# A change to a kernel

A Trainium2 kernel in raw Bass. Each change is traced through the code before it is run; then its result is given, and at the end why.

## The inputs

From the reference program:

~~~python
D_MODEL = 1024
BATCH = 1
SEQ = 512
DEPTH = 1
HEAD_DIM = 64
MIX_TOTAL_HEADS = D_MODEL // HEAD_DIM
N_ATTN_HEADS = MIX_TOTAL_HEADS // 2
N_MIX_GROUPS = MIX_TOTAL_HEADS - N_ATTN_HEADS
GQA_GROUP = 4
N_KV_HEADS = N_ATTN_HEADS // GQA_GROUP
ATTN_WIDTH = N_ATTN_HEADS * HEAD_DIM
MIX_WIDTH = N_MIX_GROUPS * HEAD_DIM
KV_WIDTH = N_KV_HEADS * HEAD_DIM
N_GATES = 3
IN_COLS = ATTN_WIDTH + 6 * KV_WIDTH + N_GATES * N_ATTN_HEADS + 2 * MIX_WIDTH
CMP_BLOCK = 32
CMP_STRIDE = 16
CMP_HIDDEN = 256
SEL_BLOCK = 64
SEL_TOPN = 16
SEL_Q_BLOCK = 64
WINDOW = 512
Q_BLOCK = 128
CHUNK = 128
D_FF = 4 * D_MODEL
ROPE_THETA = 10000.0
EPS = 1e-6
FORCE_SCORE = 1e9
kernel_name = "hymba_nsa_gmlp_hybrid_block"
_drawn_inputs = setup_inputs
def setup_inputs(seed: int = 0) -> dict:
    key = jax.random.key(seed)
    ks = jax.random.split(key, 16)
    L = DEPTH
    nrm = jax.random.normal
    x = nrm(ks[0], (BATCH, SEQ, D_MODEL), jnp.float32)
    g_mix_norm = 1.0 + 0.02 * nrm(ks[1], (L, D_MODEL), jnp.float32)
    w_in = nrm(ks[2], (L, D_MODEL, IN_COLS), jnp.float32) * D_MODEL ** -0.5
    g_q = 1.0 + 0.02 * nrm(ks[3], (L, HEAD_DIM), jnp.float32)
    g_k = 1.0 + 0.02 * nrm(ks[4], (L, 3, HEAD_DIM), jnp.float32)
    cmp_pe = 0.5 * nrm(ks[5], (L, 2, CMP_BLOCK, HEAD_DIM), jnp.float32)
    cmp_w1 = nrm(ks[6], (L, 2, CMP_BLOCK * HEAD_DIM, CMP_HIDDEN), jnp.float32) * (CMP_BLOCK * HEAD_DIM) ** -0.5
    cmp_w2 = nrm(ks[7], (L, 2, CMP_HIDDEN, HEAD_DIM), jnp.float32) * CMP_HIDDEN ** -0.5
    g_sgu = 1.0 + 0.02 * nrm(ks[8], (L, N_MIX_GROUPS, HEAD_DIM), jnp.float32)
    sp_w = nrm(ks[9], (L, N_MIX_GROUPS, CHUNK, CHUNK), jnp.float32) * CHUNK ** -0.5
    sp_b = 1.0 + 0.1 * nrm(ks[10], (L, N_MIX_GROUPS, CHUNK), jnp.float32)
    g_out = 1.0 + 0.02 * nrm(ks[11], (L, D_MODEL), jnp.float32)
    w_out = nrm(ks[12], (L, D_MODEL, D_MODEL), jnp.float32) * D_MODEL ** -0.5
    g_ffn_norm = 1.0 + 0.02 * nrm(ks[13], (L, D_MODEL), jnp.float32)
    w_ff1 = nrm(ks[14], (L, D_MODEL, D_FF), jnp.float32) * D_MODEL ** -0.5
    w_ff2 = nrm(ks[15], (L, D_FF, D_MODEL), jnp.float32) * D_FF ** -0.5
    return {"x": x, "g_mix_norm": g_mix_norm, "w_in": w_in, "g_q": g_q, "g_k": g_k,
            "cmp_pe": cmp_pe, "cmp_w1": cmp_w1, "cmp_w2": cmp_w2, "g_sgu": g_sgu,
            "sp_w": sp_w, "sp_b": sp_b, "g_out": g_out, "w_out": w_out,
            "g_ffn_norm": g_ffn_norm, "w_ff1": w_ff1, "w_ff2": w_ff2}
def setup_inputs(seed=0):
    import zlib
    import numpy as np
    out = dict(_drawn_inputs(seed))
    spreads = {}
    factors = {'g_mix_norm': 3.178,
     'g_q': 8.0,
     'g_k': 8.0,
     'g_sgu': 8.0,
     'g_out': 3.666,
     'g_ffn_norm': 3.625}
    for name, (base, spread) in spreads.items():
        noise = np.random.default_rng([zlib.crc32(name.encode()), seed]).standard_normal(out[name].shape)
        drawn = base * np.exp(spread * noise) if base else spread * noise
        out[name] = __import__('jax').numpy.asarray(drawn.astype(out[name].dtype))
    for name, factor in factors.items():
        out[name] = (out[name] * factor).astype(out[name].dtype)
    return out
~~~

## The kernel

This version passes the check below. Parts that the changes do not touch are left out, as marked.

~~~python
from contextlib import ExitStack
import concourse.bass as bass
from concourse import mybir
F32 = mybir.dt.float32
F32R = mybir.dt.float32r
BF16 = mybir.dt.bfloat16
ALU = mybir.AluOpType
ACT = mybir.ActivationFunctionType
AX = mybir.AxisListType
P = 128
SEQ, D = 512, 1024
NT = SEQ // P
NK = D // P
HD = 64
HALF = HD // 2
NH, NKV = 8, 2
GQA = NH // NKV
AW = NH * HD
NG = 8
NB = 2
CMP_STRIDE, CMP_BLOCK, CMP_HID = 16, 32, 256
NC = (SEQ - CMP_BLOCK) // CMP_STRIDE + 1
NCP = 32
# ... lines 24 to 28 left out
SCALE = HD ** -0.5
UW = 1024
RAW = 4
HL = 6
FR = 4
CW = 3 * NH + 2 * P
K_ORDER = [4, 5, 6, 7, 0, 1, 2, 3]
STREAM = ([("split", g, u) for g in ["A", "B", "C", "E"] for u in range(4)]
# ... lines 37 to 41 left out
SPLITS = [i for i, s in enumerate(STREAM) if s[0] == "split"]
NS = len(SPLITS)
NW = NS - 8
SPLIT_NO = {STREAM[i][1:]: n for n, i in enumerate(SPLITS)}
assert len(STREAM) % RAW == 0 and NF % FR == 0 and FR == RAW and (NS - FR) % HL == 0
NORMS = ([("x", t) for t in range(NT)] + [("mix", t) for t in range(NT)]
# ... lines 48 to 68 stand in the diff
for _s in SEQUENCE:
    for _i in range(0 if _s[0] in NOT_FILLS else FILLS.get(_s[0], 1)):
        FILL[(*_s, _i)] = len(FILL)
FILL_KEY = list(FILL)
OUTS = [s for s in SEQUENCE if s[0] in NOT_FILLS]
OUT = {s: i for i, s in enumerate(OUTS)}
# ... lines 75 to 77 left out
STEPS = [(t, h, b) for t in range(NT) for h in range(NH) for b in range(NB)]
NV = len(STEPS)
LEAD = 2
# ... lines 81 to 97 stand in the diff
ADD_NO = {k: n for n, k in enumerate(ADDS)}
def hybrid_block(nc, x, w512, w_c, cmp_w1, cmp_w2, cmp_pe, sp_w, sp_b, g_rows, g_heads, g_sgu,
                 g_kc, rope, w_ff1, w_ff2, y):
    ctx = ExitStack()
    with ctx:
        top = [nc.sbuf_base]
        def at(name, shape, dt, offset):
            return nc.alloc_sbuf_tensor_at(name, shape, dt, offset=offset)
# ... lines 106 to 116 left out
        w_hi_sb = sb("w_hi_sb", [P, HL, UW], F32R)
        w_lo_sb = sb("w_lo_sb", [P, HL, UW], F32R)
        o_ht = [area(NK * SEQ * 4), area(NK * SEQ * 4)]
        ht_hi = at("ht_hi", [P, NK, SEQ], F32R, o_ht[0])
        ht_lo = at("ht_lo", [P, NK, SEQ], F32R, o_ht[1])
        o_x = area(NT * D * 4)
        xs = at("xs", [P, NT, D], F32, o_x)
        o_o = area(NT * D * 4)
        o_sb = at("o_sb", [P, NT, D], F32, o_o)
        eps_sb = sb("eps_sb", [P, 1])
        ident = sb("ident", [P, P])
# ... lines 128 to 132 left out
        glog = sb("glog", [P, NT, 3 * NH])
        ssq = sb("ssq", [P, len(NORMS)])
        rstd = sb("rstd", [P, len(NORMS)])
# ... lines 136 to 146 left out
        qT = sb("qT", [P, NH, SEQ], F32R)
        kT = sb("kT", [P, NB, NKV, 2, SEQ], F32R)
# ... lines 149 to 152 left out
        t1 = at("t1", [P, 512], F32, o_t)
        t2 = at("t2", [P, 512], F32, o_t + 2048)
# ... lines 155 to 171 left out
        par = at("par", [P, 2, NKV, SEQ // 2], F32, o_x)
        blk = at("blk", [P, 2, 16, NKV, NC], F32, o_x + 4096)
# ... lines 174 to 179 stand in the diff
        vblk = at("vblk", [P, NKV, GQA * HD], F32, o_t + 12288)
        kn = at("kn", [NKV * NCP, 2, HD], F32, o_t + 14336)
# ... lines 182 to 185 left out
        ps = ctx.enter_context(nc.psum_tensor("ps", [P, 8, 512], F32))
# ... lines 187 to 189 left out
        w_hi, w_lo = sem("w_hi"), sem("w_lo")
        w_used = sem("w_used")
        cw_used = sem("cw_used")
        x_in = [sem(f"x_in{t}") for t in range(NT)]
# ... lines 194 to 200 left out
        ht_half, ht_done = sem("ht_half"), sem("ht_done")
        filled = sem("filled")
        free = [sem(f"free{b}") for b in range(4)]
        out_done, out_evac = sem("out_done"), sem("out_evac")
        h_ssq, h_sum, h_root, h_step = [sem(f"h_{k}") for k in ("ssq", "sum", "root", "step")]
        rot, st_hi, st_lo = sem("rot"), sem("st_hi"), sem("st_lo")
        blk_done = sem("blk_done")
        zv_sq, zv_sum, zv_norm = sem("zv_sq"), sem("zv_sum"), sem("zv_norm")
        sv_done, mixed = sem("sv_done"), sem("mixed")
# ... lines 210 to 219 left out
        job_done, added = sem("job_done"), sem("added")
# ... lines 221 to 226 left out
        def slot_w(n, halves, size=512):
            return halves[:, n % HL, 0:2 * size].rearrange("p (k n) -> p k n", k=2)
        def three(pe, out, l_hi, l_lo, r_hi, r_lo, start, stop):
            pe.matmul(out, l_hi, r_hi, start=start, stop=False)
            pe.matmul(out, l_hi, r_lo, start=False, stop=False)
            return pe.matmul(out, l_lo, r_hi, start=False, stop=stop)
        def fill_bank(j):
            return 4 + j % 4
        def wait_free(eng, j):
            key = FILL_KEY[j]
            if key[0] in ("x", "mixT"):
                eng.wait_ge(ht_done, HTN["x" if key[0] == "x" else "mix", key[1], key[2]] + 1)
            elif key[0] == "cmpO":
                eng.wait_ge(co_done, key[1] + 1)
            else:
                eng.wait_ge(free[j % 4], sum(FILL_KEY[i][0] not in ("x", "mixT", "cmpO")
                                             for i in range(j % 4, j + 1, 4)))
        def wait_bank(eng, j):
            if j >= 4:
                wait_free(eng, j - 4)
        def wait_fill(eng, j):
            eng.wait_ge(filled, j + 1)
# ... lines 249 to 362 left out
        def stat(m, kind, t, n=1):
# ... lines 364 to 367 left out
        def halves_of(kind, t, i, fill):
            k0 = {"x": 4 * i, "ffn": 4 * i, "mix": 4, "attn": 0}[kind]
            src = ps[:, fill, :].rearrange("p (k s) -> p k s", k=4)
            cut = (slice(None), slice(k0, k0 + 4), slice(t * P, t * P + P))
            return src, ht_hi[cut], ht_lo[cut]
# ... lines 373 to 379 stand in the diff
            return stack[:, m % 2, :, :, :].rearrange("p h e d -> p (h e d)").rearrange(
                "p (c w e d) -> p c w e d", c=NB * NKV, w=2, e=2)[:, :, w, :, :]
# ... lines 382 to 387 left out
        def _(act):
            def hi(n, width=UW):
                i = SPLITS[n]
                act.wait_ge(raw_in[i % RAW], 16 * (i // RAW + 1))
                if n >= HL:
                    wait_used(act, n - HL)
                act.activation(w_hi_sb[:, n % HL, 0:width], raw[:, i % RAW, 0:width], ACT.Copy
                               ).then_inc(w_hi, 1)
            def norm_sum(kind, t, scratch):
                j = NORM[kind, t]
                if j:
                    act.wait_ge(n_ssq, j)
                act.activation(scratch, norm_src(kind, t), ACT.Square, accum_out=stat(ssq, kind, t)
                               ).then_inc(n_ssq, 1)
            def norm_root(kind, t, n=1):
                act.wait_ge(n_ssq, NORM[kind, t + n - 1] + 1)
# ... lines 404 to 428 stand in the diff
                n = NH if which == 0 else NB * NKV
                act.activation(hrs[:, which, t, 0:n], hss[:, which, t, 0:n], ACT.Sqrt,
                               bias=eps_sb[:, :], scale=1.0 / HD).then_inc(h_root, 1)
            def evac_q(t):
                o = OUT["out", "A", t]
                wait_out(act, ("out", "A", t))
                act.activation(o_sb[:, t, AW:], ps[:, o % 4, :], ACT.Square).then_inc(h_ssq, 1)
                act.activation(o_sb[:, t, 0:AW], ps[:, o % 4, :], ACT.Copy).then_inc(out_evac, 1)
            def evac_kv(t):
                o = OUT["out", "B", t]
                src = ps[:, o % 4, :].rearrange("p (b w n) -> p b w n", b=NB, w=2)
                wait_out(act, ("out", "B", t))
                if t >= 2:
                    act.wait_ge(h_sum, NT + t - 1)
                act.activation(sqk[:, t % 2, :].rearrange("p (b n) -> p b n", b=NB), src[:, :, 0, :],
                               ACT.Square).then_inc(h_ssq, 1)
                act.activation(zk[:, t, :].rearrange("p (b n) -> p b n", b=NB), src[:, :, 0, :], ACT.Copy)
                act.activation(v_sb[:, t, :, :], src[:, :, 1, :], ACT.Copy).then_inc(out_evac, 1)
            def stack_hi(m):
# ... lines 448 to 453 left out
                else:
                    act.activation(kstack(m, 0).bitcast(F32R), k_dup(), ACT.Copy).then_inc(st_hi, 1)
            def fill_evac(key, i, dst, scale=1.0):
                j = FILL[(*key, i)]
                wait_fill(act, j)
                act.activation(dst, ps[:, fill_bank(j), :].rearrange("p (h s) -> p h s", h=dst.shape[1]),
                               ACT.Copy, scale=scale).then_inc(free[j % 4], 1)
# ... lines 461 to 506 stand in the diff
            stack_hi(6)
            stats_root(1, 3)
            def evac_cmp_in(kv):
                o = OUT["cmp_in", kv]
                wait_out(act, ("cmp_in", kv))
                for g in range(NKV):
                    for odd in range(2):
                        last = act.activation(par[HD * odd:HD * odd + HD, kv, g, :],
                                              ps[HD * g:HD * g + HD, o % 4, odd::2], ACT.Copy)
                last.then_inc(out_evac, 1)
# ... lines 517 to 522 stand in the diff
            k_evac(2)
            def evac_gelu(g, t):
                o = OUT["out", g, t]
                wait_out(act, ("out", g, t))
                dst = o_sb[:, t, 0:AW] if g == "E" else o_sb[:, t, AW:]
                act.activation(dst, ps[:, o % 4, :], ACT.Gelu_apprx_tanh).then_inc(out_evac, 1)
# ... lines 529 to 533 left out
            def evac_hid_t(kv):
# ... lines 535 to 538 left out
                for half in range(2):
                    rows = src[:, half, 0:NKV * NC].rearrange("p (g n) -> p g n", g=NKV)
                    if kv == 0:
                        last = act.activation(hid_k[:, half, :, 0:NC], rows, ACT.Copy)
                    else:
# ... lines 544 to 561 stand in the diff
            act.activation(ksq[:, :], ps[0:NKV * NCP, fill_bank(j), 0:HD], ACT.Square,
                           accum_out=ksum[0:NKV * NCP, 0:1]).then_inc(kc_sq, 1)
# ... lines 564 to 575 stand in the diff
            evac_gelu("D", 0)
            j = FILL["kcmpT", 0]
            wait_fill(act, j)
            for e in range(2):
                rows = slice(HD * e, HD * e + HD)
                last = act.activation(kcT[rows, :, e, :], ps[rows, fill_bank(j), 0:NKV * NCP].rearrange(
                    "p (g n) -> p g n", g=NKV), ACT.Copy, scale=gkc_sb[rows, :])
            last.then_inc(free[j % 4], 1)
# ... lines 584 to 590 stand in the diff
            evac_gelu("D", 2)
# ... lines 592 to 598 stand in the diff
                wait_fill(act, j)
                act.activation(pcT[:, 4 * i:4 * i + 4, :], ps[:, fill_bank(j), :].rearrange("p (i s) -> p i s", i=4),
                               ACT.Copy).then_inc(free[j % 4], 1)
            def c_evac(i):
                j = FILL["cmpO", i, 0]
# ... lines 604 to 623 stand in the diff
                act.wait_ge(s_max, v + 1)
                if v >= 3:
                    act.wait_ge(pt_done, v - 2)
                elif v == 2:
                    act.wait_ge(filled, FILL["cmpPT", 1, 0] + 1)
                act.activation(p_sb[:, v % 3, 0:n], ps[:, v % SBANKS, 0:n], ACT.Exp, bias=nmax[:, v:v + 1],
                               accum_out=psum_p[:, t, h, b:b + 1]).then_inc(p_done, 1)
            def pt(v):
                n = P * (STEPS[v][0] + 1)
                act.wait_ge(pt_done, v + 1)
                if v >= 3:
# ... lines 635 to 649 stand in the diff
                    hi(25)
# ... lines 651 to 659 left out
                if s == 54:
                    norm_root("attn", 2)
                if s in (46, 56):
# ... lines 663 to 673 stand in the diff
            def f_hi(slot, count, used=None):
# ... lines 675 to 714 left out
        def _(dve):
            def lo(n, width=UW):
                i = SPLITS[n]
                dve.wait_ge(w_hi, n + 1)
                dve.tensor_tensor(w_lo_sb[:, n % HL, 0:width], raw[:, i % RAW, 0:width],
                                  w_hi_sb[:, n % HL, 0:width].bitcast(F32), ALU.subtract).then_inc(w_lo, 1)
# ... lines 721 to 748 left out
            def ht_lo_evac(kind, t, i):
                n = HTN[kind, t, i]
# ... lines 751 to 767 stand in the diff
                steps[0] += 1
# ... lines 769 to 781 left out
            def rotate(m):
                z, _, n = heads(m)
                w, t = m // NT, m % NT
                dve.wait_ge(h_root, m + 1)
                r = hrs[:, w, t, 0:n]
                link(dve.reciprocal(r, r))
                wait_evac(m)
                link(dve.tensor_tensor(z, z, bc(r.unsqueeze(2), [P, n, HD]), ALU.mult))
                if w == 0:
                    link(dve.tensor_tensor(z, z, bc(gh_sb[:, 0:1, :], [P, n, HD]), ALU.mult))
                else:
                    z4 = z.rearrange("p (b g) d -> p b g d", b=NB)
                    link(dve.tensor_tensor(z4, z4, bc(gh_sb[:, 1:3, :].unsqueeze(2), [P, NB, NKV, HD]), ALU.mult))
                if m:
                    dve.wait_ge(st_lo, m)
                a = t1[:, 0:n * HD].rearrange("p (h d) -> p h d", d=HD)
                b = t2[:, 0:n * HD].rearrange("p (h d) -> p h d", d=HD)
                dve.tensor_tensor(a, z, bc(rope_sb[:, t, 0:1, :], [P, n, HD]), ALU.mult)
                dve.tensor_tensor(b[:, :, 0:HALF], z[:, :, HALF:], bc(rope_sb[:, t, 1:2, 0:HALF], [P, n, HALF]), ALU.mult)
                link(dve.tensor_tensor(b[:, :, HALF:], z[:, :, 0:HALF], bc(rope_sb[:, t, 1:2, HALF:], [P, n, HALF]), ALU.mult))
                dve.tensor_tensor(a, a, b, ALU.add).then_inc(rot, 1)
# ... lines 803 to 805 left out
            def stack_lo(m):
                dve.wait_ge(st_hi, m + 1)
                if m < NT:
                    s = stack[:, m % 2]
                    dve.tensor_tensor(s[:, :, 1, :].bitcast(F32R), t1[:, :].rearrange("p (h d) -> p h d", h=NH),
                                      s[:, :, 0, :], ALU.subtract).then_inc(st_lo, 1)
# ... lines 812 to 870 stand in the diff
                    src = par[:, kv, :, :].rearrange("p g (n e) -> p e g n", e=8)[:, :, :, half:half + NC]
                    pe = pe_sb[:, kv, 8 * half:8 * half + 8]
                    last = dve.tensor_tensor(blk[:, kv, 8 * half:8 * half + 8, :, :], src,
                                             bc(pe.unsqueeze(2).unsqueeze(3), [P, 8, NKV, NC]), ALU.add)
# ... lines 875 to 887 stand in the diff
            dve.wait_ge(kc_rstd, 1)
            j = FILL["kcmp", 0]
            dve.tensor_scalar(kn[:, :, :], bc(ps[0:R, fill_bank(j), 0:HD].unsqueeze(1), [R, 2, HD]),
                              ksum[0:R, 1:2], None, ALU.mult).then_inc(free[j % 4], 1)
# ... lines 892 to 894 left out
            for g in range(NKV):
                for r in range(GQA):
                    last = dve.tensor_copy(vblk[NCP * r:NCP * r + NCP, g, r * HD:r * HD + HD],
# ... lines 898 to 901 left out
            for t in range(NT):
                z = o_sb[:, t, 0:AW].rearrange("p (h d) -> p h d", h=NG)
                dve.tensor_tensor(z, z, bc(hrs[:, 2, t, :].unsqueeze(2), [P, NG, HD]), ALU.mult).then_inc(h_step, 1)
                steps[0] += 1
# ... lines 906 to 913 stand in the diff
                j = FILL["cs", i, 0]
# ... lines 915 to 917 left out
                dve.tensor_tensor(dst, src, bc(cmp_mask[:, 2 * i:2 * i + 2, :].unsqueeze(2), [P, 2, NH, NCP]),
                                  ALU.add).then_inc(free[j % 4], 1)
# ... lines 920 to 932 left out
            for i in range(4):
                j = FILL["sp", i, 0]
                wait_fill(dve, j)
                for g in (2 * i, 2 * i + 1):
                    src = ps[:, fill_bank(j), (g % 2) * 256:(g % 2) * 256 + 256].rearrange("p (c d) -> p c d", c=NT)
                    last = dve.tensor_scalar(o_sb[:, :, g * HD:g * HD + HD], src, spb_sb[:, g:g + 1], None, ALU.add)
                last.then_inc(free[j % 4], 1)
            def mix(t):
# ... lines 941 to 960 left out
            dve.tensor_tensor(c3, c3, gates[:, :, :, 0], ALU.mult).then_inc(c_step, 1)
# ... lines 962 to 984 stand in the diff
                if v >= 3:
# ... lines 986 to 992 left out
            def combine(t, q):
# ... lines 994 to 1001 left out
                for b in range(NB):
                    last = dve.tensor_tensor(tmp[:, b, cols].rearrange("p (h d) -> p h d", h=4),
# ... lines 1004 to 1008 left out
            def add(kind, t, h):
                c = slice(h * AW, h * AW + AW)
                dve.wait_ge(job_done, JOB[kind, t, h] + 1)
                if kind == "mixo":
                    dve.wait_ge(x_again[t], 16)
                    dve.wait_ge(n_rstd, NT + 1)
                else:
                    dve.wait_ge(n_rstd, NT + 2 + (0, 0, 1, 2)[t])
# ... lines 1017 to 1033 stand in the diff
                    lo(25)
                if s == 34:
# ... lines 1036 to 1042 left out
                if s >= 8 + LAG - 1 and (s - LAG) % 8 == 7:
                    t, q = (s - LAG) // 16, (s - LAG) // 8 % 2
# ... lines 1045 to 1062 stand in the diff
                dve.tensor_tensor(w_lo_sb[:, slot, :], raw[:, slot, :], w_hi_sb[:, slot, :].bitcast(F32),
                                  ALU.subtract).then_inc(w_lo, 1)
# ... lines 1065 to 1076 left out
            dve.tensor_scalar(r2, stat(ssq, "ffn", 0, NT), 1.0 / D, EPS, ALU.mult, ALU.add).then_inc(r2_step, 1)
# ... lines 1078 to 1107 left out
                dve.scalar_tensor_tensor(out=x2, in0=ps[:, 2 * t:2 * t + 2, :], scalar=stat(rstd, "ffn", t),
                                         in1=x2, op0=ALU.mult, op1=ALU.add).then_inc(final, 1)
        @block.tensor
        def _(pe):
            pe.wait_ge(ident_made, 2)
            def rows_t(kind, t, halves=(0, 1)):
                for i in halves:
                    if kind in ("mix", "attn") and i:
                        continue
# ... lines 1117 to 1127 stand in the diff
                if o >= 4:
                    pe.wait_ge(out_evac, o - 3)
                if g == "A":
# ... lines 1131 to 1136 stand in the diff
                    for k in range(2):
                        c = (slice(None), 2 * u + k, slice(t * P, t * P + P))
                        last = three(pe, ps[:, o % 4, :], ht_hi[c], ht_lo[c], wh[:, k, :], wl[:, k, :],
                                     u + k == 0, u == 3 and k == 1)
                    if t == NT - 1:
                        last.then_inc(w_used, 1)
                if t < NT - 1:
                    last.then_inc(out_done, 1)
# ... lines 1145 to 1159 stand in the diff
                for kt in range(NK):
                    n = SPLIT_NO["C", kt // 2]
                    c = slice(3 * NH + kv * P, 3 * NH + kv * P + P)
                    last = three(pe, ps[:, o % 4, :], slot_w(n, w_hi_sb, CW)[:, kt % 2, c],
# ... lines 1164 to 1169 left out
            def stack_t(m):
# ... lines 1171 to 1173 left out
                for i in range(FILLS[kind]):
                    j = FILL[kind, t, i]
                    wait_bank(pe, j)
                    for k in range(4):
                        src = s[:, (4 * i + k) * P:(4 * i + k + 1) * P] if i < 2 else o_sb[:, t, k * P:k * P + P]
                        last = pe.transpose(ps[:, fill_bank(j), k * P:k * P + P], src, ident[:, :])
                    last.then_inc(filled, 1)
            def spatial(i):
# ... lines 1182 to 1256 left out
            def cmp_values(t):
                j = FILL["cmpO", t, 0]
                wait_bank(pe, j)
                wait_free(pe, FILL["cmpPT", t // 2, 0])
                for g in range(NKV):
                    mm = pe.matmul(ps[:, fill_bank(j), g * 256:g * 256 + 256], pcT[:, 2 * t + g, :],
# ... lines 1263 to 1273 stand in the diff
                if v >= SBANKS:
                    pe.wait_ge(p_done, v - SBANKS + 1)
# ... lines 1276 to 1302 left out
            def project(kind, t, half, c):
# ... lines 1304 to 1307 left out
                if c == 0 and half == 0:
                    pe.wait_ge(ht_done, HTN["mix" if kind == "mixo" else "attn", t, 0] + 1)
                rows = (slice(None), k0 + c, slice(t * P, t * P + P))
                return three(pe, ps[:, JOB_BANK[kind, t, half], :], ht_hi[rows], ht_lo[rows],
                             slot_w(n, w_hi_sb)[:, c % 2, :], slot_w(n, w_lo_sb)[:, c % 2, :], c == 0, c == 3)
            def job(k, c):
# ... lines 1314 to 1320 stand in the diff
                    if c == 3:
                        mm.then_inc(job_done, 1)
            pe.wait_ge(masks_made, MASKS)
            pe.wait_ge(out_evac, len(OUTS))
# ... lines 1325 to 1347 stand in the diff
                    c = slice(k * P, k * P + P)
                    mm = three(pe, ps[:, 4 + j, :], w_hi_sb[:, j, c], w_lo_sb[:, j, c], ht_hi[:, k, :],
                               ht_lo[:, k, :], k == 0, k == NK - 1)
                return mm
            pe.wait_ge(ht_done, HTN["ffn", NT - 1, 0] + 1)
# ... lines 1353 to 1442 left out
~~~

## The check

Each version is built for the chip and then run in the instruction-level simulator with its race detector on. The run must end, and the outputs must be finite and agree with the reference within bounds. A version can fail by a data race, a semaphore race, a deadlock, NaN or inf, wrong values, a read of memory that it has not written, or a refusal by the build. The simulator fills memory that was never written with NaN and refuses most reads of bytes that still belong to an earlier tile. The race detector takes semaphore waits and drains, with what follows from them, as order. Queue order serves between TensorE's matmuls and transposes, except in the row-tile case below; on another engine it does not order a compute instruction's write after an earlier compute instruction's read, whatever the distance. It also counts as data races, when nothing orders them, two engines on one PSUM bank and 32-partition quadrant, reads included; two matmuls from different row tiles of one tiling mode into one bank and quadrant; and two Pool instructions in which different Q7 cores both read or both write the same 16 partitions, the cores being counted from each operand's start partition. A wait on an engine's compute instruction covers its earlier compute instructions. Most reads of SBUF or PSUM bytes last written under another tensor's name are refused, padding included.

## Change 1, to the kernel above

~~~diff
--- before.py
+++ after.py
@@ -48,21 +48,21 @@
          + [("attn", 0), ("attn", 1), ("ffn", 0), ("attn", 2), ("ffn", 1), ("attn", 3), ("ffn", 2), ("ffn", 3)])
 NORM = {n: i for i, n in enumerate(NORMS)}
 KINDS = ["x", "mix", "attn", "ffn"]
-HT = [(k, t, i) for k, t in NORMS[:2 * NT] + [("attn", 0), ("attn", 1), ("ffn", 0), ("attn", 2), ("ffn", 1),
-                                              ("ffn", 2), ("attn", 3), ("ffn", 3)]
-      for i in range(2 if k in ("x", "ffn") else 1)]
+HT = ([("x", t, i) for t in range(NT) for i in range(2)] + [("mix", t, 0) for t in range(NT)]
+      + [("attn", 0, 0), ("attn", 1, 0), ("ffn", 0, 0), ("ffn", 0, 1), ("attn", 2, 0), ("ffn", 1, 0),
+         ("ffn", 1, 1), ("ffn", 2, 0), ("attn", 3, 0), ("ffn", 2, 1), ("ffn", 3, 0), ("ffn", 3, 1)])
 HTN = {k: n for n, k in enumerate(HT)}
 ROWS = [k for k in HT if k[0] != "x" or k[2] == 0]
 ROWN = {k: n for n, k in enumerate(ROWS)}
-SEQUENCE = [("x", 0), ("out", "A", 0), ("x", 1), ("out", "A", 1), ("x", 2), ("out", "A", 2),
-            ("x", 3), ("out", "A", 3), ("q", 0), ("out", "B", 0), ("q", 1), ("out", "B", 1),
-            ("q", 2), ("out", "B", 2), ("q", 3), ("out", "B", 3),
-            ("gate",), ("k", 0), ("cmp_in", 0), ("k", 1), ("cmp_in", 1), ("k", 2),
+SEQUENCE = [("x", 0), ("x", 1), ("out", "A", 0), ("x", 2), ("out", "A", 1), ("x", 3), ("out", "A", 2),
+            ("out", "A", 3), ("out", "B", 0), ("q", 0), ("out", "B", 1), ("q", 1),
+            ("out", "B", 2), ("q", 2), ("out", "B", 3), ("q", 3),
+            ("gate",), ("k", 0), ("cmp_in", 0), ("k", 1), ("gateT",), ("cmp_in", 1), ("k", 2),
             ("out", "E", 0), ("k", 3), ("out", "E", 1), ("hid", 0), ("out", "E", 2), ("hidT", 0),
-            ("hid", 1), ("out", "E", 3), ("hidT", 1), ("kcmp",), ("vcmp",), ("out", "D", 0), ("kcmpT",),
+            ("hid", 1), ("kcmp",), ("out", "E", 3), ("hidT", 1), ("out", "D", 0), ("vcmp",), ("kcmpT",),
             ("out", "D", 1), ("cs", 0), ("cs", 1), ("sp", 0), ("sp", 1), ("sp", 2), ("sp", 3),
-            ("out", "D", 2), ("mixT", 0), ("out", "D", 3), ("cmpPT", 0), ("cmpPT", 1), ("mixT", 1),
-            ("mixT", 2), ("cmpO", 0), ("cmpO", 1), ("cmpO", 2), ("cmpO", 3), ("mixT", 3)]
+            ("out", "D", 2), ("out", "D", 3), ("mixT", 0), ("mixT", 1), ("cmpPT", 0), ("cmpPT", 1),
+            ("cmpO", 0), ("cmpO", 1), ("cmpO", 2), ("cmpO", 3)]
 FILLS = {"x": 2, "q": 3, "k": 2}
 NOT_FILLS = ("out", "gate", "cmp_in")
 FILL = {}
@@ -81,17 +81,18 @@
 LAG = 2
 SBANKS = 3
 JB = 3
-JOBS = {("mixo", t, h): 1 + 4 * (4 * h + t) for h in range(2) for t in range(NT)}
-JOBS.update({("attn", 0, 0): 34, ("attn", 1, 0): 35, ("attno", 0, 0): 36, ("attno", 0, 1): 40,
-             ("ffn", 0, 0): 44, ("ffn", 0, 1): 45, ("attno", 1, 0): 46, ("attno", 1, 1): 50, ("attn", 2, 0): 54,
-             ("attno", 2, 0): 55, ("ffn", 1, 0): 59, ("ffn", 1, 1): 60, ("attno", 2, 1): 61})
+JOBS = {("mix", 2, 0): 0, ("mix", 3, 0): 1}
+JOBS.update({("mixo", t, h): 2 + 4 * (4 * h + t) for h in range(2) for t in range(NT)})
+JOBS.update({("attn", 0, 0): 34, ("attno", 0, 0): 35, ("attn", 1, 0): 39, ("attno", 0, 1): 40, ("ffn", 0, 0): 44,
+             ("attno", 1, 0): 45, ("ffn", 0, 1): 49, ("attno", 1, 1): 50, ("attn", 2, 0): 54,
+             ("attno", 2, 0): 55, ("ffn", 1, 0): 59, ("ffn", 1, 1): 61, ("ffn", 2, 0): 63})
 CHUNKS = {v + c: (k, c) for k, v in JOBS.items() for c in range(4 if k[0] in ("mixo", "attno") else 1)}
 ENDS = {v + (3 if k[0] in ("mixo", "attno") else 0): k for k, v in JOBS.items()}
 assert max(CHUNKS) < NV + LAG and len(CHUNKS) == sum(4 if k[0] in ("mixo", "attno") else 1 for k in JOBS)
-TAIL = [("ffn", 2, 0), ("ffn", 2, 1), ("attn", 3, 0), ("attno", 3, 0), ("attno", 3, 1), ("ffn", 3, 0), ("ffn", 3, 1)]
+TAIL = [("attno", 2, 1), ("attn", 3, 0), ("ffn", 2, 1), ("attno", 3, 0), ("ffn", 3, 0), ("attno", 3, 1), ("ffn", 3, 1)]
 JOB_BANK = {k: JB for k in JOBS}
-JOB_BANK.update({("ffn", 2, 0): 3, ("ffn", 2, 1): 4, ("attn", 3, 0): 0, ("attno", 3, 0): 1, ("attno", 3, 1): 2,
-                 ("ffn", 3, 0): 3, ("ffn", 3, 1): 0})
+JOB_BANK.update({("attno", 2, 1): 3, ("attn", 3, 0): 0, ("ffn", 2, 1): 3, ("attno", 3, 0): 1, ("ffn", 3, 0): 0,
+                 ("attno", 3, 1): 2, ("ffn", 3, 1): 3})
 JOB = {k: n for n, k in enumerate(list(JOBS) + TAIL)}
 JOB_KEY = list(JOB)
 ADDS = [k for k in JOB if k[0] in ("mixo", "attno")]
@@ -174,6 +175,7 @@
         spw_sb = at("spw_sb", [P, NG, P], F32, o_x + 12288)
         cw2_sb = sb("cw2_sb", [P, 2, 2, HD])
         pe_sb = sb("pe_sb", [P, 2, 16])
+        gate_t = at("gate_t", [3 * NH, SEQ], F32, o_o + 3 * D * 4 + 2048)
         pc = at("pc", [P, NT, NKV, GQA, NCP], F32, o_t + 4096)
         pcT = at("pcT", [P, NT * NKV, P], F32, o_t + 8192)
         hid = at("hid", [NKV * NC, 2, CMP_HID], F32, o_t + 8192)
@@ -373,7 +375,7 @@
         def ht_bank(kind, t, i):
             if kind == "x":
                 return fill_bank(FILL["x", t, i])
-            if kind == "mix":
+            if ("mixT", t, 0) in FILL and kind == "mix":
                 return fill_bank(FILL["mixT", t, 0])
             return JOB_BANK[kind, t, i]
         def kstack(m, w):
@@ -404,25 +406,14 @@
                 act.activation(stat(rstd, kind, t, n), stat(ssq, kind, t, n), ACT.Sqrt, bias=eps_sb[:, :],
                                scale=1.0 / norm_width(kind)).then_inc(n_root, 1)
             def ht_hi_evac(kind, t, i):
-                if kind in ("x", "mix"):
+                if (kind, t, i) not in JOB:
                     act.wait_ge(filled, FILL["x" if kind == "x" else "mixT", t, i] + 1)
                 else:
                     act.wait_ge(job_done, JOB[kind, t, i] + 1)
                 src, h, _ = halves_of(kind, t, i, ht_bank(kind, t, i))
                 act.activation(h, src, ACT.Copy).then_inc(ht_half, 1)
             act.wait_ge(eps_made, 1)
-            for t in range(NT):
-                act.wait_ge(x_in[t], 16)
-                norm_sum("x", t, o_sb[:, NT - 1, :])
-                norm_root("x", t)
-                if t == 0:
-                    hi(0)
-                for i in range(2):
-                    ht_hi_evac("x", t, i)
-                if t == 0:
-                    hi(1)
-                    hi(2)
-                    hi(3)
+            act.activation(rstd[:, 4 * NT - 1:4 * NT], eps_sb[:, :], ACT.Sqrt)
             def stats_root(which, t):
                 c = which * NT + t + 1
                 act.wait_ge(h_sum, c)
@@ -461,46 +452,66 @@
             def q_evac(t):
                 s = slice(t * P, t * P + P)
                 fill_evac(("q", t), 0, qT[:, 0:4, s], SCALE)
+                fill_evac(("q", t), 1, qT[:, 4:8, s], SCALE)
                 fill_evac(("q", t), 2, qcT[:, :, s])
             def k_evac(t):
-                fill_evac(("k", t), 0, kT[:, 0, :, :, t * P:t * P + P].rearrange("p g w s -> p (g w) s"))
+                for b in range(NB):
+                    fill_evac(("k", t), b, kT[:, b, :, :, t * P:t * P + P].rearrange("p g w s -> p (g w) s"))
+            def x_norm(t):
+                act.wait_ge(x_in[t], 16)
+                norm_sum("x", t, o_sb[:, NT - 1, :])
+                norm_root("x", t)
+            def x_hi(t):
+                ht_hi_evac("x", t, 0)
+                ht_hi_evac("x", t, 1)
+            x_norm(0)
+            hi(0)
+            x_hi(0)
+            hi(1)
+            x_norm(1)
+            hi(2)
+            hi(3)
+            x_hi(1)
+            x_norm(2)
+            x_norm(3)
+            hi(4)
+            hi(5)
+            x_hi(2)
             evac_q(0)
             stats_root(0, 0)
-            hi(4)
             stack_hi(0)
+            x_hi(3)
             evac_q(1)
             stats_root(0, 1)
-            hi(5)
             stack_hi(1)
             evac_q(2)
             stats_root(0, 2)
             hi(6)
             hi(7)
             evac_q(3)
+            evac_kv(0)
             q_evac(0)
             stack_hi(2)
             stats_root(0, 3)
-            evac_kv(0)
             hi(8, 2 * CW)
+            evac_kv(1)
             q_evac(1)
             stack_hi(3)
             stats_root(1, 0)
-            evac_kv(1)
             hi(9, 2 * CW)
+            evac_kv(2)
             q_evac(2)
             stack_hi(4)
             stats_root(1, 1)
-            evac_kv(2)
             hi(10, 2 * CW)
             hi(11, 2 * CW)
+            evac_kv(3)
             q_evac(3)
             stack_hi(5)
             stats_root(1, 2)
-            evac_kv(3)
             o = OUT["gate",]
             wait_out(act, ("gate",))
-            act.activation(glog[:, :, :], ps[:, o % 4, 0:NT * 3 * NH].rearrange("p (t c) -> p t c", t=NT),
-                           ACT.Copy).then_inc(out_evac, 1)
+            act.activation(gate_t[:, :], ps[0:3 * NH, o % 4, :], ACT.Copy).then_inc(out_evac, 1)
             hi(12)
             hi(13)
             k_evac(0)
@@ -517,6 +528,10 @@
             evac_cmp_in(0)
             k_evac(1)
             stack_hi(7)
+            j = FILL["gateT", 0]
+            wait_fill(act, j)
+            act.activation(glog[:, :, :], ps[:, fill_bank(j), 0:NT * 3 * NH].rearrange("p (t c) -> p t c", t=NT),
+                           ACT.Copy).then_inc(free[j % 4], 1)
             hi(14)
             hi(15)
             evac_cmp_in(1)
@@ -544,18 +559,28 @@
                         last = act.activation(hid_v[:, half, :, :, 0:NC], bc(rows.unsqueeze(2), [P, NKV, GQA, NC]),
                                               ACT.Copy)
                 last.then_inc(free[j % 4], 1)
+            def zv_square(t):
+                act.wait_ge(out_evac, OUT["out", "E", t] + 1)
+                act.wait_ge(st_lo, 2 * NT)
+                if t >= 2:
+                    act.wait_ge(zv_sum, t - 1)
+                act.activation((t1, t2)[t % 2][:, :], o_sb[:, t, 0:AW], ACT.Square).then_inc(zv_sq, 1)
             evac_gelu("E", 0)
             hi(16)
             k_evac(3)
+            zv_square(0)
             evac_gelu("E", 1)
+            zv_square(1)
             hi(17)
             evac_hid(0)
             evac_gelu("E", 2)
+            zv_square(2)
             evac_hid_t(0)
             evac_hid(1)
-            evac_gelu("E", 3)
             hi(18)
             hi(19)
+            evac_gelu("E", 3)
+            zv_square(3)
             evac_hid_t(1)
             j = FILL["kcmp", 0]
             wait_fill(act, j)
@@ -564,12 +589,6 @@
             act.wait_ge(kc_sq, 1)
             act.activation(ksum[0:NKV * NCP, 1:2], ksum[0:NKV * NCP, 0:1], ACT.Sqrt,
                            bias=eps_sb[0:NKV * NCP, :], scale=1.0 / HD).then_inc(kc_root, 1)
-            for t in range(NT):
-                act.wait_ge(out_evac, OUT["out", "E", t] + 1)
-                act.wait_ge(st_lo, 2 * NT)
-                if t >= 2:
-                    act.wait_ge(zv_sum, t - 1)
-                act.activation((t1, t2)[t % 2][:, :], o_sb[:, t, 0:AW], ACT.Square).then_inc(zv_sq, 1)
             act.wait_ge(zv_sum, NT)
             act.activation(hrs[:, 2, :, :], hss[:, 2, :, :], ACT.Sqrt, bias=eps_sb[:, :], scale=1.0 / HD
                            ).then_inc(h_root, 1)
@@ -584,7 +603,7 @@
             hi(20)
             hi(21)
             evac_gelu("D", 1)
-            act.wait_ge(out_evac, OUT["gate",] + 1)
+            wait_free(act, FILL["gateT", 0])
             act.activation(glog[:, :, :], glog[:, :, :], ACT.Exp, scale=-1.0).then_inc(g_exp, 1)
             act.wait_ge(cs_step, 3)
             act.activation(pc[:, :, :, :, :], pc[:, :, :, :, :], ACT.Exp, scale=SCALE).then_inc(c_exp, 1)
@@ -592,7 +611,6 @@
             for t in range(2):
                 act.wait_ge(mixed, t + 1)
                 norm_sum("mix", t, (t1, t2)[t % 2][:, :])
-            ht_hi_evac("mix", 0, 0)
             evac_gelu("D", 3)
             def pct_evac(i):
                 j = FILL["cmpPT", i, 0]
@@ -604,20 +622,17 @@
                 wait_fill(act, j)
                 act.wait_ge(mixed, i + 1)
                 act.activation(o_sb[:, i, 0:AW], ps[:, fill_bank(j), :], ACT.Copy).then_inc(co_done, 1)
+            act.wait_ge(mixed, 3)
+            norm_sum("mix", 2, t1[:, :])
+            ht_hi_evac("mix", 0, 0)
+            ht_hi_evac("mix", 1, 0)
+            act.wait_ge(mixed, 4)
+            norm_sum("mix", 3, t2[:, :])
             pct_evac(0)
             pct_evac(1)
-            act.wait_ge(mixed, 3)
-            norm_sum("mix", 2, t1[:, :])
-            act.wait_ge(mixed, 4)
-            norm_sum("mix", 3, t2[:, :])
             norm_root("mix", 0, NT)
-            ht_hi_evac("mix", 1, 0)
-            ht_hi_evac("mix", 2, 0)
             for i in range(NT):
                 c_evac(i)
-            ht_hi_evac("mix", 3, 0)
-            hi(22)
-            hi(23)
             def exp(v):
                 t, h, b = STEPS[v]
                 n = P * (t + 1)
@@ -635,15 +650,19 @@
                     act.wait_ge(pv_done, v - 2)
                 act.activation(pt_sb[:, v % 3, 0:n], ps[:, 4 + v % 2, 0:n], ACT.Copy).then_inc(pt_evac[1], 1)
             def job_act(k):
-                if k is not None and k[0] in ("attn", "ffn"):
+                if k in HTN:
                     ht_hi_evac(*k)
             for w in range(NV + LEAD + LAG):
+                s = w - LEAD
+                job_act(ENDS.get(s))
                 if w < NV:
                     exp(w)
-                s = w - LEAD
                 if 0 <= s < NV and s % 2 == 1:
                     pt(s)
-                job_act(ENDS.get(s))
+                if s == 6:
+                    hi(22)
+                if s == 8:
+                    hi(23)
                 if s == 22:
                     hi(24)
                 if s == 25:
@@ -663,11 +682,10 @@
                     t = (s - 46) // 10
                     act.wait_ge(added, ADD_NO["attno", t, 1] + 1)
                     norm_sum("ffn", t, scr[:, :])
-            for i in range(2):
-                ht_hi_evac("ffn", 2, i)
-            ht_hi_evac("attn", 3, 0)
             act.wait_ge(o_evac, 2 * NT)
             norm_sum("attn", 3, scr[:, 0:AW])
+            ht_hi_evac("attn", 3, 0)
+            ht_hi_evac("ffn", 2, 1)
             norm_root("attn", 3)
             act.wait_ge(added, ADD_NO["attno", 2, 1] + 1)
             norm_sum("ffn", 2, scr[:, :])
@@ -751,17 +769,12 @@
                 dve.wait_ge(ht_half, n + 1)
                 src, h, l = halves_of(kind, t, i, ht_bank(kind, t, i))
                 dve.tensor_tensor(l, src, h.bitcast(F32), ALU.subtract).then_inc(ht_done, 1)
-            for t in range(NT):
+            def x_rows(t):
                 norm_inv("x", t)
                 norm_rows("x", t)
-                if t == 0:
-                    lo(0)
+            def x_lo(t):
                 ht_lo_evac("x", t, 0)
                 ht_lo_evac("x", t, 1)
-                if t == 0:
-                    lo(1)
-                    lo(2)
-                    lo(3)
             dve.wait_ge(tables_in, 16 * 7)
             steps = [0]
             def link(ins):
@@ -812,59 +825,54 @@
                 else:
                     dve.tensor_tensor(kstack(m, 1).bitcast(F32R), k_dup(), kstack(m, 0), ALU.subtract
                                       ).then_inc(st_lo, 1)
-            def q_evac(t):
-                j = FILL["q", t, 1]
-                wait_fill(dve, j)
-                dve.tensor_scalar(qT[:, 4:8, t * P:t * P + P], ps[:, fill_bank(j), :].rearrange("p (h s) -> p h s", h=4),
-                                  SCALE, None, ALU.mult).then_inc(free[j % 4], 1)
-            def k_evac(t):
-                j = FILL["k", t, 1]
-                wait_fill(dve, j)
-                dve.tensor_copy(kT[:, 1, :, :, t * P:t * P + P].rearrange("p g w s -> p (g w) s"),
-                                ps[:, fill_bank(j), :].rearrange("p (h s) -> p h s", h=4)).then_inc(free[j % 4], 1)
+            x_rows(0)
+            lo(0)
+            x_lo(0)
+            lo(1)
+            x_rows(1)
+            lo(2)
+            lo(3)
+            x_lo(1)
+            x_rows(2)
+            x_rows(3)
+            lo(4)
+            lo(5)
+            x_lo(2)
             head_sum(0)
-            lo(4)
             rotate(0)
             stack_lo(0)
+            x_lo(3)
             head_sum(1)
-            lo(5)
             rotate(1)
             stack_lo(1)
             head_sum(2)
+            rotate(2)
             lo(6)
-            rotate(2)
             lo(7)
-            q_evac(0)
             stack_lo(2)
             head_sum(3)
             rotate(3)
             lo(8, 2 * CW)
-            q_evac(1)
             stack_lo(3)
             head_sum(4)
             rotate(4)
             lo(9, 2 * CW)
-            q_evac(2)
             stack_lo(4)
             head_sum(5)
             rotate(5)
             lo(10, 2 * CW)
             lo(11, 2 * CW)
-            q_evac(3)
             stack_lo(5)
             head_sum(6)
             rotate(6)
             lo(12)
             lo(13)
-            k_evac(0)
             stack_lo(6)
             head_sum(7)
             rotate(7)
-            k_evac(1)
             stack_lo(7)
             lo(14)
             lo(15)
-            k_evac(2)
             def blocks(kv):
                 dve.wait_ge(out_evac, OUT["cmp_in", kv] + 1)
                 for half in range(2):
@@ -875,13 +883,16 @@
                 last.then_inc(blk_done, 1)
             blocks(0)
             lo(16)
-            k_evac(3)
             blocks(1)
-            lo(17)
             for t in range(NT):
                 dve.wait_ge(zv_sq, t + 1)
                 dve.tensor_reduce(hss[:, 2, t, :], (t1, t2)[t % 2][:, :].rearrange("p (h d) -> p h d", h=NG),
                                   AX.X, ALU.add).then_inc(zv_sum, 1)
+                if t == 1:
+                    lo(17)
+                if t == 2:
+                    lo(18)
+                    lo(19)
             R = NKV * NCP
             dve.wait_ge(kc_root, 1)
             dve.reciprocal(ksum[0:R, 1:2], ksum[0:R, 1:2]).then_inc(kc_rstd, 1)
@@ -906,8 +917,6 @@
             for t in range(NT):
                 dve.wait_ge(h_step, steps[0] - NT + 1 + t)
                 dve.tensor_tensor(o_sb[:, t, 0:AW], o_sb[:, t, 0:AW], gsgu_sb[:, :], ALU.mult).then_inc(zv_norm, 1)
-            lo(18)
-            lo(19)
             lo(20)
             dve.wait_ge(masks_made, MASKS)
             for i in range(2):
@@ -962,23 +971,18 @@
             dve.wait_ge(c_step, 4)
             dve.tensor_tensor(rows, rows, bc(ccf[:, :].unsqueeze(2), [P, NT * NH, NCP]), ALU.mult
                               ).then_inc(c_probs, 1)
-            ht_lo_evac("mix", 0, 0)
             mix(2)
             norm_rows("mix", 2)
             mix(3)
+            ht_lo_evac("mix", 0, 0)
+            ht_lo_evac("mix", 1, 0)
             norm_rows("mix", 3)
-            ht_lo_evac("mix", 1, 0)
-            ht_lo_evac("mix", 2, 0)
             def row_max(v):
                 n = P * (STEPS[v][0] + 1)
                 dve.wait_ge(s_done, v + 1)
                 dve.tensor_reduce(nmax[:, v:v + 1], ps[:, v % SBANKS, 0:n], AX.X, ALU.max, negate=True
                                   ).then_inc(s_max, 1)
-            row_max(0)
-            ht_lo_evac("mix", 3, 0)
             norm_inv("mix", 0, NT)
-            lo(22)
-            lo(23)
             def pt(v):
                 n = P * (STEPS[v][0] + 1)
                 dve.wait_ge(pt_done, v + 1)
@@ -1017,17 +1021,21 @@
                 dve.scalar_tensor_tensor(out=xs[:, t, c], in0=ps[:, JOB_BANK[kind, t, h], :],
                                          scalar=stat(rstd, {"mixo": "mix", "attno": "attn"}[kind], t),
                                          in1=xs[:, t, c], op0=ALU.mult, op1=ALU.add).then_inc(added, 1)
-            for w in range(1, NV + LEAD + LAG):
+            for w in range(NV + LEAD + LAG):
+                s = w - LEAD
+                k = ENDS.get(s)
+                if k in HTN:
+                    ht_lo_evac(*k)
                 if w < NV:
                     row_max(w)
-                s = w - LEAD
                 if 0 <= s < NV and s % 2 == 0:
                     pt(s)
-                k = ENDS.get(s)
-                if k is not None and k[0] in ("mixo", "attno"):
+                if k in ADD_NO:
                     add(*k)
-                elif k is not None:
-                    ht_lo_evac(*k)
+                if s == 7:
+                    lo(22)
+                if s == 9:
+                    lo(23)
                 if s == 23:
                     lo(24)
                 if s == 26:
@@ -1045,18 +1053,13 @@
                     combine(t, q)
                     if q == 1:
                         dve.wait_ge(o_evac, 2 * t + 2)
-                        if t == NT - 1:
-                            continue
                         norm_rows("attn", t)
-                if s in (43, 54):
-                    norm_rows("ffn", (0, 1)[s == 54], 0)
-                    norm_rows("ffn", (0, 1)[s == 54], 1)
-            norm_rows("ffn", 2, 0)
+                if s in (40, 44, 50, 54, 60):
+                    norm_rows("ffn", (s - 40) // 10, {0: 0, 4: 1}[s % 10])
+            add("attno", 2, 1)
             norm_rows("ffn", 2, 1)
-            norm_rows("attn", 3)
-            ht_lo_evac("ffn", 2, 0)
+            ht_lo_evac("attn", 3, 0)
             ht_lo_evac("ffn", 2, 1)
-            ht_lo_evac("attn", 3, 0)
             norm_inv("attn", 3)
             def f_lo(slot, count):
                 dve.wait_ge(w_hi, count)
@@ -1117,11 +1120,12 @@
                     bank = ht_bank(kind, t, i)
                     src = norm_dst(kind, t, slice(i * AW, i * AW + AW))
                     pe.wait_ge(n_rows, ROWN[kind, t, 0 if kind == "x" else i] + 1)
-                    if kind in ("x", "mix"):
+                    filling = (kind, t, i) not in JOB
+                    if filling:
                         wait_bank(pe, FILL["x" if kind == "x" else "mixT", t, i])
                     for k in range(4):
                         last = pe.transpose(ps[:, bank, k * P:k * P + P], src[:, k * P:k * P + P], ident[:, :])
-                    last.then_inc(filled if kind in ("x", "mix") else job_done, 1)
+                    last.then_inc(filled if filling else job_done, 1)
             def output(g, t):
                 s = ("out", g, t)
                 o = OUT[s]
@@ -1131,6 +1135,8 @@
                     pe.wait_ge(ht_done, 2 * t + 2)
                 for u in range(4):
                     n = SPLIT_NO[g, u]
+                    if g == "A" and u == 3 and t < NT - 1:
+                        rows_t("x", t + 1)
                     if t == 0:
                         pe.wait_ge(w_lo, n + 1)
                     wh, wl = slot_w(n, w_hi_sb), slot_w(n, w_lo_sb)
@@ -1145,15 +1151,21 @@
             def gate():
                 o = OUT["gate",]
                 pe.wait_ge(out_evac, o - 3)
-                pe.wait_ge(w_lo, SPLIT_NO["C", 3] + 1)
+                for kt in range(NK):
+                    n = SPLIT_NO["C", kt // 2]
+                    pe.wait_ge(w_lo, n + 1)
+                    last = three(pe, ps[0:3 * NH, o % 4, :], slot_w(n, w_hi_sb, CW)[:, kt % 2, 0:3 * NH],
+                                 slot_w(n, w_lo_sb, CW)[:, kt % 2, 0:3 * NH], ht_hi[:, kt, :], ht_lo[:, kt, :],
+                                 kt == 0, kt == NK - 1)
+                last.then_inc(out_done, 1)
+            def gate_back():
+                j = FILL["gateT", 0]
+                wait_bank(pe, j)
+                pe.wait_ge(out_evac, OUT["gate",] + 1)
                 for t in range(NT):
-                    for kt in range(NK):
-                        n = SPLIT_NO["C", kt // 2]
-                        c = (slice(None), kt, slice(t * P, t * P + P))
-                        last = three(pe, ps[:, o % 4, t * 3 * NH:(t + 1) * 3 * NH], ht_hi[c], ht_lo[c],
-                                     slot_w(n, w_hi_sb, CW)[:, kt % 2, 0:3 * NH],
-                                     slot_w(n, w_lo_sb, CW)[:, kt % 2, 0:3 * NH], kt == 0, kt == NK - 1)
-                last.then_inc(out_done, 1)
+                    last = pe.transpose(ps[:, fill_bank(j), t * 3 * NH:(t + 1) * 3 * NH], gate_t[:, t * P:t * P + P],
+                                        ident[0:3 * NH, 0:3 * NH])
+                last.then_inc(filled, 1)
             def cmp_in(kv):
                 o = OUT["cmp_in", kv]
                 pe.wait_ge(out_evac, o - 3)
@@ -1263,11 +1275,12 @@
                                    vblk[:, g, :], start=True, stop=True)
                 mm.then_inc(filled, 1)
             RUN = {"x": lambda t: rows_t("x", t), "out": output, "q": stack_t, "k": lambda t: stack_t(NT + t),
-                   "gate": gate, "cmp_in": cmp_in, "sp": spatial, "hid": hidden, "hidT": hidden_t,
+                   "gate": gate, "gateT": gate_back, "cmp_in": cmp_in, "sp": spatial, "hid": hidden, "hidT": hidden_t,
                    "kcmp": kcmp, "vcmp": vcmp, "kcmpT": kcmp_t, "mixT": lambda t: rows_t("mix", t),
                    "cs": cmp_scores, "cmpPT": cmp_probs_t, "cmpO": cmp_values}
             for s in SEQUENCE:
-                RUN[s[0]](*s[1:])
+                if s[0] != "x" or s[1] == 0:
+                    RUN[s[0]](*s[1:])
             def scores(v):
                 t, h, b = STEPS[v]
                 n = P * (t + 1)
@@ -1314,7 +1327,7 @@
                 before = [p for p in JOB_KEY[:JOB[k]] if JOB_BANK[p] == JOB_BANK[k]]
                 if c == 0 and before:
                     job_taken(pe, before[-1])
-                if k[0] in ("attn", "ffn"):
+                if k in HTN:
                     rows_t(k[0], k[1], (k[2],))
                 else:
                     mm = project(*k, c)
@@ -1325,23 +1338,26 @@
             for v in range(LEAD):
                 scores(v)
             for v in range(NV + LAG):
+                if v in CHUNKS and CHUNKS[v][0] in HTN:
+                    job(*CHUNKS[v])
                 if v + LEAD < NV:
                     scores(v + LEAD)
                 if v < NV:
                     probs_t(v)
-                if v in CHUNKS:
+                if v in CHUNKS and CHUNKS[v][0] in ADD_NO:
                     job(*CHUNKS[v])
                 if v >= LAG:
                     values(v - LAG)
             pe.wait_ge(p_done, NV)
             for b in range(NB):
                 pe.wait_ge(pt_evac[b], NV // 2)
-            for k in TAIL:
-                if k[0] == "ffn" and k[1] == NT - 1:
-                    continue
-                for c in range(4 if k[0] == "attno" else 1):
+            for k in TAIL[:4]:
+                for c in range(4 if k in ADD_NO else 1):
                     job(k, c)
+            for c in range(3):
+                job(("attno", NT - 1, 1), c)
             job(("ffn", NT - 1, 0), 0)
+            job(("attno", NT - 1, 1), 3)
             pe.wait_ge(o_evac, 2 * NT)
             def hidden_part(j, ks):
                 for k in ks:
~~~

### Trace

1. Hunks.
- `HT`, `SEQUENCE`: x fills hoisted, q fills follow B outputs, new fill `gateT`, `mixT` 2 and 3 dropped; `HTN`, `FILL` and banks 4 to 7 shift.
- `JOBS`, `TAIL`, `JOB_BANK`: mix 2 and 3 become bank-3 jobs; steps and tail banks move.
- `gate_t`: new name inside `o_sb`.
- `ht_bank`, `ht_hi_evac`: `filled` or `job_done` chosen by `JOB`; ScalarE x loop replaced by a Sqrt into `rstd`.
- ScalarE: takes all q and k evacuations; prologue reordered; gate into `gate_t`, then `glog`; `zv_square` hoisted; `g_exp` wait; mix order; `job_act`, `hi(22)`, `hi(23)`; tail.
- VectorE: `q_evac`, `k_evac` removed; prologue, `lo(17..19)`, `lo(22)`, `lo(23)`, mix, loop and tail reordered.
- TensorE: `filling`; `rows_t("x", t + 1)` inside `output`; `gate`, `gate_back`; loop; tail.

2. Numbering. Fills: x 0 to 7, q0 8-10, q1 11-13, q2 14-16, q3 17-19, k0 20-21, k1 22-23, gateT 24 (bank 4), k2 25-26, k3 27-28, hid0 29, hidT0 30, hid1 31, kcmp 32, hidT1 33, vcmp 34, kcmpT 35, cs 36-37, sp 38-41, mixT 42-43, cmpPT 44-45, cmpO 46-49. Outputs: A 0-3, B 4-7, gate 8, cmp_in 9-10, E 11-14, D 15-18. `HTN`: x 0-7, mix 8-11, attn0 12, attn1 13, ffn(0,·) 14-15, attn2 16, ffn(1,·) 17-18, ffn(2,0) 19, attn3 20, ffn(2,1) 21. TensorE emits x(t+1) inside `output("A", t)`, so `filled` follows this numbering.

3. Warm-up Sqrt. `rstd[:, 15:16]` is the last of 16 columns. It follows `act.wait_ge(eps_made, 1)`, so `eps_sb` is written. A later writer of that column sits behind semaphore waits on later ScalarE instructions, which cover earlier ones.

4. Prologue, cycle? TensorE: x0, A0 u=0..2 (`w_lo` 1..3), x1 fills 2,3 (`n_rows` 2), u=3 (`w_lo` 4). VectorE gives `x_rows(1)` before `lo(2)`, `lo(3)`. ScalarE `hi(4)`, `hi(5)` have n < `HL` = 6, so no `wait_used`. x3 in A2 needs `x_rows(3)`, ahead of `x_lo(2)`, and `ht_done` 3, 4 from `x_lo(1)`. `hi(6)` needs `w_used` of split 0, given in A3 after `ht_done` 8; `x_hi(3)` and `x_lo(3)` precede `hi(6)` and `lo(6)`. B0 needs `out_evac` 1 and `lo(7)`; `rotate(2)` ahead of it needs `stats_root(0, 2)`, which precedes `hi(6)`. No cycle appears.

5. `x_norm` scratch `o_sb[:, 3, :]`: all four `x_norm` precede `evac_q(3)`; `norm_root("x", 3)` waits `n_ssq` 4 before it. Ordered.

6. Moved q and k evacuations. Each goes through `fill_evac`, which waits `filled` and increments `free[j % 4]`. `free[0]` first receives j = 8, 12, 16, 20, 24, 28, 32: ScalarE in that order up to 28; 32 comes from VectorE after fill 32, whose bank wait covers 28. The counts in `wait_free` stay unambiguous.

7. `gate_t` is `[24, 512]` fp32 at `o_o + 12288 + 2048`: the bytes of `o_sb[0:24, 3, AW:]`. Previous use: `evac_q(3)` writes the squares; `head_sum(3)` (left out) reads them; `stats_root(0, 3)` waits `h_sum` 4 on ScalarE before the gate evacuation. The gate copy writes the whole of `gate_t` under that name; `gate_back` reads after `out_evac` 9. Next printed writer: `evac_gelu("D", 3)` into `o_sb[:, 3, AW:]`, after ScalarE waited `filled` 25. No printed line reads that half as `o_sb` in between.

8. `gate` matmul: stationary `[128, 24]` float32r, moving `[128, 512]`, output 24 partitions of bank 0, one group, `start` at kt = 0. The Trainium skill, PSUM — Partial Sum Buffer, limits one output to 512 fp32 columns in one bank; this fits. `out_evac` 5 means `evac_kv(0)` left bank 0. The printed lines say nothing of a float32r limit on 24 columns.

9. `gate_back`: four transposes of `[24, 128]` into columns 0-95 of bank 4, all operands from partition 0, hence one row tile. `wait_bank(24)` frees fill 20. ScalarE reads exactly columns 0:96. The Exp waits `free[0]` = 5 (8, 12, 16, 20, 24), the `glog` copy itself.

10. `zv_square`. It waits `st_lo` 8, so `rotate` and `stack_lo` are done with `t1`, `t2`. `zv_square(2)` waits `zv_sum` 1; VectorE reaches that reduce after `blocks(1)`, which needs only `out_evac` 11. `hi(18)` now precedes `evac_gelu("E", 3)`; it needs split 12 used, signalled by the E3 matmuls, which wait `out_evac` 11 and follow kcmp, fed by `evac_hid_t(0)`, already issued. `lo(17)` follows `zv_sq` 2, `lo(18)` follows `zv_sq` 3. The kcmp evacuation is after `zv_sum` 4; hidT1 (j=33) waits fills 29 and 31. `hid` at `o_t + 8192` lies beyond `t2`.

11. Mix. ScalarE `norm_sum("mix", 2, t1)` waits `n_ssq` for its predecessor. Fills 46, 47 wait `ht_done` 9, 10; `ht_lo_evac("mix", 0)` follows `mix(3)`, and ScalarE's `ht_hi_evac` for 0 and 1 precede its `mixed` 4 wait. Could `c_evac(2)`, `c_evac(3)` overwrite rows that jobs mix 2, 3 still transpose? `c_evac` writes `o_sb[:, i, 0:AW]`; `halves_of` puts mix at k0 = 4, the upper half; `norm_dst` is left out.

12. Bank 3 first use, job mix 2 at v=0: after `pe.wait_ge(out_evac, 19)`, so E3 (o=14, bank 2), D0 (o=15, bank 3) are evacuated. Later jobs pass `job_taken` on the previous key.

13. Order of `job_done`. `JOB` follows dictionary order: steps 0, 1, 2…30, 34, 35, 39, 40, 44, 45, 49, 50, 54, 55, 59, 61, 63, ascending. Evacuation order of `HTN` keys: 10, 11, 12, 13, 14, 15, 16, 17, 18, 19, then 20, 21; it matches `HT`. `added`: loop adds, then `add("attno", 2, 1)`, as in `ADDS`.

14. `n_rows` order. VectorE: attn0 at s=17, attn1 33, ffn(0,0) 40, ffn(0,1) 44, attn2 49, ffn(1,0) 50, ffn(1,1) 54, ffn(2,0) 60, attn3 65, ffn(2,1). `ROWS` agrees. Each follows its add: attno(0,0) ends 38, (0,1) 43, (1,0) 48, (1,1) 53, (2,0) 58. The waits in `norm_rows` are left out. The raw rows are read by TensorE jobs at 44, 49, 59, 61, 63, all later.

15. Loop cycle? TensorE runs the `HTN` job first in step v; ScalarE and VectorE evacuate it first in s = v. Its inputs come from earlier steps. mixo(0,1) at step 18 needs splits 22, 23, given at s = 7, 9. ffn(0,0) overwrites `ht` k 0-3 of t=0 at 44, after attno(0,1) ends at 43 on TensorE; ffn(0,1) after all mixo. ffn(2,0) at 63 writes `ht_hi[:, 0:4, 256:384]`. attno(2,1), now in the tail, reads `ht_hi[rows]` and `ht_lo[rows]` for t=2, with attn at k0 = 0: the same bytes.

16. Following that. `project` for attno(2,1) has half 1, so no `ht_done` wait; `job_taken` on ffn(2,0), bank 3, waits for its evacuation. The overwrite is therefore ordered before the read: no race. attno(2,1) multiplies the transposed ffn rows in place of the attn rows; t=2 columns 512:1024 of `xs` get a wrong, finite addend. The tail repeats it: ffn(3,0) is issued before `job(("attno", 3, 1), 3)`, and its ScalarE evacuation writes `ht_hi` k 0-3 of t=3, while chunk c=3 reads k=3 afterwards. In the passing code ffn(2,·) came after attno(2,1). The value of `k0` in `project` is left out; only chunks 0-3 hold attn.

17. Weighing. The overwrite in steps 15-16 is certain on every schedule, ordered by semaphores, and earlier than the possible tail race on t=3. That race depends on the waits of the unprinted ffn(3,0) evacuation; if unordered, the detector would stop the run before any comparison. As printed, `ht_hi_evac` waits only `job_done` of ffn(3,0), which precedes chunk 3, so nothing orders that write against the read. A race is reported during the run, wrong values only at its end; the forecast is a data race, with wrong values second.

Verdict before the run: it fails with a data race (chance of passing: 12 in 100).

### Result

The version failed with a data race.

~~~text
RaceCondition: Single-core race (core 0)
WRITE(ht_hi_52) without proper synchronization with prior op READ(ht_hi_52) which is PE instruction #1418, but this WRITE is only synchronized with PE instructions through #1416.
Prior Instruction I-4092 :  PE Matmult out=[dt.float32@ps_set+1024:[[4096, 128], [1, 512]]] in=[dt.float32r@w_lo_sb_51_set+3584:[[6144, 128], [1, 512]], dt.float32r@ht_hi_52_set+1920:[[4096, 128], [1, 128]]] start_tensor_calc=False stop_tensor_calc=False tile_size=(128, 128) tile_position=(0, 0) 
Current Instruction I-1003 : ACT Activation wait:S[job_done]>=28 out=[dt.float32r@ht_hi_52_set+384:[[4096, 128], [512, 4], [1, 128]]] in=[dt.float32@ps_set:[[4096, 128], [1, 512]], 0, 1, 0] func=ActivationFunctionType.Copy  update:S[ht_half]++1
Prior Instruction Traceback:
  File 
~~~

## Trying a fix

Step 16 found it: the ScalarE write at `ht_hi` +384, released by `job_done` 28 for ffn(3,0), meets chunk 3's PE read #1418 at +1920, past #1416. Each `attno(t, 1)` must precede `ffn(t, 0)`; step 15's t=2 overwrite gets the same order.

~~~diff
--- before.py
+++ after.py
@@ -86,11 +86,12 @@
 JOBS.update({("attn", 0, 0): 34, ("attno", 0, 0): 35, ("attn", 1, 0): 39, ("attno", 0, 1): 40, ("ffn", 0, 0): 44,
              ("attno", 1, 0): 45, ("ffn", 0, 1): 49, ("attno", 1, 1): 50, ("attn", 2, 0): 54,
-             ("attno", 2, 0): 55, ("ffn", 1, 0): 59, ("ffn", 1, 1): 61, ("ffn", 2, 0): 63})
+             ("attno", 2, 0): 55, ("ffn", 1, 0): 59, ("ffn", 1, 1): 60, ("attno", 2, 1): 61,
+             ("ffn", 2, 0): 65})
 CHUNKS = {v + c: (k, c) for k, v in JOBS.items() for c in range(4 if k[0] in ("mixo", "attno") else 1)}
 ENDS = {v + (3 if k[0] in ("mixo", "attno") else 0): k for k, v in JOBS.items()}
 assert max(CHUNKS) < NV + LAG and len(CHUNKS) == sum(4 if k[0] in ("mixo", "attno") else 1 for k in JOBS)
-TAIL = [("attno", 2, 1), ("attn", 3, 0), ("ffn", 2, 1), ("attno", 3, 0), ("ffn", 3, 0), ("attno", 3, 1), ("ffn", 3, 1)]
+TAIL = [("attn", 3, 0), ("ffn", 2, 1), ("attno", 3, 0), ("attno", 3, 1), ("ffn", 3, 0), ("ffn", 3, 1)]
 JOB_BANK = {k: JB for k in JOBS}
-JOB_BANK.update({("attno", 2, 1): 3, ("attn", 3, 0): 0, ("ffn", 2, 1): 3, ("attno", 3, 0): 1, ("ffn", 3, 0): 0,
+JOB_BANK.update({("attn", 3, 0): 0, ("ffn", 2, 1): 3, ("attno", 3, 0): 1, ("ffn", 3, 0): 0,
                  ("attno", 3, 1): 2, ("ffn", 3, 1): 3})
 JOB = {k: n for n, k in enumerate(list(JOBS) + TAIL)}
@@ -1057,5 +1058,4 @@
                 if s in (40, 44, 50, 54, 60):
                     norm_rows("ffn", (s - 40) // 10, {0: 0, 4: 1}[s % 10])
-            add("attno", 2, 1)
             norm_rows("ffn", 2, 1)
             ht_lo_evac("attn", 3, 0)
@@ -1355,8 +1355,5 @@
                 for c in range(4 if k in ADD_NO else 1):
                     job(k, c)
-            for c in range(3):
-                job(("attno", NT - 1, 1), c)
             job(("ffn", NT - 1, 0), 0)
-            job(("attno", NT - 1, 1), 3)
             pe.wait_ge(o_evac, 2 * NT)
             def hidden_part(j, ks):
~~~

Both feed-forward writes now wait for a job issued after the last attention-projection read of the same bytes. `attno(2, 1)` takes steps 61 to 64 and `ffn(2, 0)` step 65, below the limit of 66; job, add and row numbering stay in issue order, and `TAIL[:4]` now ends with `attno(3, 1)`. The loop order shows no cycle. The left-out tail, row waits and other changes that never reached comparison remain the risk. Chance of passing: 77 in 100.

The patched version passed the check.

The run confirms that the patched version passes, though it was not run on a chip. The patch cures the race at t=3. The t=2 hunk was never tested alone, so that fault is not proven. "Each `attno(t, 1)` must precede `ffn(t, 0)`" is too strong: only the evacuation has to follow; a wait there would serve at t=3. Given up: `attno(2, 1)` in the tail, `ffn(1, 1)` at step 61, `ffn(2, 0)` at step 63, and ffn(3,0)'s transposes before chunk 3.

## Why change 1 failed

The rule: a semaphore wait on a compute instruction covers it and the compute instructions issued before it on that engine, never a later one. It comes from the check's notion of order, and the Trainium skill, TensorE: Matmul & The Clock Gate, states that matmuls end in program order. Before the change all of attno(3,1) was issued ahead of ffn(3,0), so the same wait covered every read.

A chip is exposed too (not run): engines order only through semaphores, so the matmul can read ffn rows.

The trace in hindsight. Steps 16 and 17 decided it, and what they say of the write for ffn(3,0) holds.

The message settles two doubts: the evacuation call in the unprinted part carries no wait beyond `job_done`, and attno reads chunk 3 of `ht_hi` at t=3, which fits `k0` = 0 in `project`. The t=2 overwrite, "certain on every schedule", rested on left-out lines. The failing run stopped before any comparison, and the patched version moved those jobs along with the others, so it stays unconfirmed. Steps 3, 7, 10, 11, 14 and 15 also leaned on left-out lines (`head_sum`, `norm_dst`, `norm_rows`, the splits used by mixo). The patched version's pass shows no fault at those places, without showing the lines themselves.

To carry over. When jobs on TensorE are reordered or split and two kinds share one SBUF region, list every matmul that still reads the old contents. Check that each is, or is issued before, a compute instruction whose increment the overwriting engine waits for, directly or through another engine, or that an explicit drain on TensorE, with what follows from it, orders the two.
